# A change to a kernel

A Trainium2 kernel in Tile. Each change is traced through the code before it is run; then its result is given, and at the end why.

## The inputs

From the reference program:

~~~python
D_MODEL = 1024
BATCH = 1
SEQ = 512
DEPTH = 2
CHUNK = 64
Q_BLOCK = 128
PLE_DIM = 256
MLA_HEADS = 4
MLA_NOPE = 64
MLA_ROPE = 32
MLA_V = 64
MLA_Q_RANK = 192
MLA_KV_RANK = 128
ROPE_THETA = 10000.0
DIFF_HEADS = 4
DIFF_QK = 64
DIFF_V = 2 * DIFF_QK
SB_HEADS = 4
SB_D = 64
REL_BUCKETS = 32
REL_MAX_DIST = 128
N_EXPERTS = 16
N_GROUPS = 4
EXPERTS_PER_GROUP = N_EXPERTS // N_GROUPS
TOP_K = 2
D_EXPERT = 512
MLA_IN = MLA_Q_RANK + MLA_KV_RANK + MLA_ROPE
DIFF_IN = 2 * DIFF_HEADS * 2 * DIFF_QK + DIFF_HEADS * DIFF_V
SB_IN = 3 * SB_HEADS * SB_D
D_IN = MLA_IN + DIFF_IN + SB_IN
D_MIX = MLA_HEADS * MLA_V + DIFF_HEADS * DIFF_V + SB_HEADS * SB_D
DEEPNORM_ALPHA = (2 * DEPTH) ** 0.25
DEEPNORM_BETA = (8 * DEPTH) ** -0.25
EPS = 1e-5
NEG_INF = -1e30
kernel_name = "hybrid_chunk_causal_mla_diff_stickbreak_moe"
~~~

The reference program's inputs, by name, type and shape:

~~~text
x: float32 [1, 512, 1024]
p: float32 [2, 1, 512, 256]
positions: int32 [1, 512]
w_in: float32 [2, 1024, 2656]
mla_q_norm: float32 [2, 192]
mla_w_uq: float32 [2, 192, 384]
mla_kv_norm: float32 [2, 128]
mla_w_ukv: float32 [2, 128, 512]
diff_lambda_q1: float32 [2, 64]
diff_lambda_k1: float32 [2, 64]
diff_lambda_q2: float32 [2, 64]
diff_lambda_k2: float32 [2, 64]
diff_subln: float32 [2, 128]
rel_bias: float32 [32, 4]
w_o: float32 [2, 1024, 1024]
ln1_g: float32 [2, 1024]
ln1_b: float32 [2, 1024]
router_w: float32 [1024, 16]
router_b: float32 [16]
w_gate: float32 [2, 16, 1024, 512]
w_up: float32 [2, 16, 1024, 512]
w_down: float32 [2, 16, 512, 1024]
ple_proj: float32 [2, 256, 1024]
ple_gate: float32 [2, 1024, 1024]
ln2_g: float32 [2, 1024]
ln2_b: float32 [2, 1024]
~~~

## The kernel

This version passes the check below. Parts that the changes do not touch are left out, as marked.

~~~python
import math
from contextlib import ExitStack
from fractions import Fraction
import concourse.bass as bass
import concourse.tile as tile
from concourse import mybir
from concourse._compat import with_exitstack
F32 = mybir.dt.float32
F32R = mybir.dt.float32r
BF = mybir.dt.bfloat16
I32 = mybir.dt.int32
U32 = mybir.dt.uint32
AF = mybir.ActivationFunctionType
OP = mybir.AluOpType
AX = mybir.AxisListType
NEG = -1e30
EPS = 1e-5
L, S, D, NT = 2, 512, 1024, 4
NE, DE = 16, 512
ALPHA = (2 * L) ** 0.25
LINE = 640
CAP = 112
B_AT = (1152, 512, 768, 0)
STEPS = [(None, 15), (-90, 14), (-63, 13), (-45, 12), (-31, 11), (-22, 10), (-15, 9), (-11, 8), (-7, 7), (-6, 6),
         (-5, 5), (-4, 4), (-3, 3), (-2, 2), (-1, 1), (0, 0), (1, 17), (2, 18), (3, 19), (4, 20), (5, 21), (6, 22),
         (7, 23), (8, 24), (12, 25), (16, 26), (23, 27), (32, 28), (46, 29), (64, 30), (91, 31)]
C_ID, C_IOTA = 0, 128
C_COL = 256
# ... lines 29 to 31 left out
C_KEEP = C_T8 + 8
C_STRICT, C_CHUNK, C_TRI = C_KEEP, C_KEEP + 128, C_KEEP + 192
C_ALL = C_TRI + 128
# ... lines 35 to 55 left out
TWO_PI = 2 * Fraction("3.14159265358979323846264338327950288419716939937510582")
def parts(x):
    out = []
    for bits in (9, 21, 48):
        v = Fraction(round(x * 2 ** bits), 2 ** bits)
        out.append(float(v))
        x -= v
    return out
def residue(w):
    x = Fraction(2) ** w
    return x - round(x / TWO_PI) * TWO_PI
@with_exitstack
def tile_kernel(ctx, tc, A, out):
    nc = tc.nc
    V, SC, PE, G = nc.vector, nc.scalar, nc.tensor, nc.gpsimd
    f32 = lambda ap: ap.bitcast(F32)
    one = ctx.enter_context(tc.tile_pool(name="one", bufs=1))
    w2 = ctx.enter_context(tc.tile_pool(name="w2", bufs=5))
    w4 = ctx.enter_context(tc.tile_pool(name="w4", bufs=4))
    sm = ctx.enter_context(tc.tile_pool(name="sm", bufs=4))
    ps = ctx.enter_context(tc.tile_pool(name="ps", bufs=2, space=bass.MemoryType.PSUM))
    dr = ctx.enter_context(tc.tile_pool(name="dr", bufs=1, space=bass.MemoryType.DRAM))
    FLEX = (10, 13)
    MRING = [(4, 6), (14, 15), (5, 7)]
    TEMP = 11
    LAST = 8
    TPOS = 3
    SLOTS = [i for i in range(15) if i not in (*FLEX, TEMP, LAST)]
    RA = one.tile([128, len(SLOTS), 2048], F32R, name="RA")
    NRAW = 3
    RAW = one.tile([128, NRAW, 2048], F32, name="RAW")
    VB = one.tile([128, 4096], F32, name="VB")
    CT = one.tile([128, C_KEEP], F32, name="CT")
    IDB = one.tile([128, 128], BF, name="IDB")
    STB = one.tile([128, 128], BF, name="STB")
    CHB = one.tile([128, 64], BF, name="CHB")
    IOB = one.tile([128, 128], BF, name="IOB")
    TRB = one.tile([128, 128], BF, name="TRB")
    ONB = one.tile([128, 128], BF, name="ONB")
    ONF = one.tile([128, 128], F32, name="ONF")
    MLA_FIRST = (3, 2)
    MLA_REST = "a1 a0 n3 n2 n1 t3 l3 n0 t2 l2 t1 l1 t0 l0"
    FETCHED = (("u", 0, 0), ("u", 0, 1), ("d", 0, 0))
    LAST_RING = [(14, 12), (5, 7), (0, 2), (1, 3), (4, 6)]
    ON_POOL = (0,)
    HALF = one.tile([128, 8], F32, name="HALF")
    lnp = ctx.enter_context(tc.tile_pool(name="lnp", bufs=1))
    RW = one.tile([128, 8, 32], F32R, name="RW")
    RB = one.tile([128, 16], F32, name="RB")
    ID = CT[:, C_ID:C_ID + 128]
    col = lambda k: CT[:, k:k + 1]
    bias_d = dr.tile([4, 128, 1280], F32, name="bias_d")
    row_d = dr.tile([4, LINE], F32, name="row_d")
    line_d = dr.tile([4, 128, LINE], F32, name="line_d")
    tab_d = dr.tile([3, 16, 512], F32, name="tab_d")
    h1_d = [dr.tile([S, D], F32, name=f"h1_{i}") for i in range(L)]
    h2_d = [dr.tile([S, D], F32, name=f"h2_{i}") for i in range(L)]
    ov_d = [dr.tile([2, 4, NE, 128], I32, name=f"ov_{i}") for i in range(L)]
    y_d = [dr.tile([S, D], F32, name=f"y_{i}") for i in range(L)]
    def acc(tag="mm"):
        return ps.tile([128, 512], F32, tag=tag, name=tag)
    def trp():
        return ps.tile([128, 4, 128], F32, tag="tr", name="trp")
    def after(later, earlier, wait=mybir.DependencyClass.NoSync):
        for e in earlier:
            tc.add_manual_dep(later.ins, e.ins.name, mybir.DependencyInfo(wait, mybir.DependencyReason.DATA),
                              reason="order")
    def hint(label):
        E = mybir.EngineType
        tc.mark_branch_hint_location(label, "LikelyTaken", engines=[E.PE, E.DVE, E.Activation, E.Pool, E.SP])
    def R(slot, off, n, k=None):
        ap = (RA[:, SLOTS.index(slot)] if slot in SLOTS else state[f"slot{slot}"])[:, off:off + n]
        return ap.rearrange("p (k n) -> p k n", k=k) if k else ap
    def bc(src, n):
        return bass.AP(tensor=src.tensor, offset=src.offset, ap=[[0, 128], [1, n]])
    def column(src, n):
        return bass.AP(tensor=src.tensor, offset=src.offset, ap=[[1, n], [1, 1]])
    k1024 = lambda t: t.rearrange("p (k c) -> p k c", c=1024)
    k512 = lambda t: t.rearrange("p (k c) -> p k c", c=512)
    k256 = lambda t: t.rearrange("p (k c) -> p k c", c=256)
    tsl = lambda t: slice(t * 128, (t + 1) * 128)
    def take(name, dtype, tag="LN"):
        state[name] = lnp.tile([128, 2048], dtype, name=name, tag=tag)
    state = {"ring": [0, 1, 2], "hold": [], "first": [], "copies": [], "log": []}
    take("LN", F32)
    def raw_chunk(pieces, n):
        i = state["ring"].pop(0)
        state["ring"].append(i)
        t = (RAW[:, i] if i < NRAW else state[f"raw{i}"])[:, :n]
        for view, src in pieces:
            d = nc.sync.dma_start(view(t), src)
            state["last_load"] = d
            if state["hold"]:
                after(d, state["hold"], mybir.DependencyClass.Sync)
        return t
    def split(src, hi, lo, scale=None):
        if scale is None:
            return [SC.copy(hi, src), V.tensor_sub(lo, src, f32(hi))]
        return [SC.activation(hi, src, AF.Copy, scale=scale),
                V.scalar_tensor_tensor(lo, src, scale, f32(hi), op0=OP.mult, op1=OP.subtract)]
    def convert(raw, pair, n):
        hi, lo = R(pair[0], 0, n), R(pair[1], 0, n)
        for a in range(0, n, 1024):
            b = min(n, a + 1024)
            cast = SC.copy(hi[:, a:b], raw[:, a:b])
            after(cast, state["copies"])
            state["subs"] = [V.tensor_sub(lo[:, a:b], raw[:, a:b], f32(hi[:, a:b]))]
            after(state["subs"][0], state["first"])
            state["log"].append((cast, state["subs"][0]))
        return hi, lo
    def chunk512(src, pair):
        hi, lo = convert(raw_chunk([(k512, src)], 2048), pair, 2048)
        return k512(hi), k512(lo)
    def mm3(o, sh, sl, mh, ml, start, stop):
        PE.matmul(o, sh, mh, start=start, stop=False)
        PE.matmul(o, sh, ml, start=False, stop=False)
        return PE.matmul(o, sl, mh, start=False, stop=stop)
    HS = (0, 1, 2, 3)
    def hT(part, k):
        return R(HS[2 * part + k // 4], (k % 4) * 512, 512)
    def rows_to_T(row, t, tags=("tr", "tr"), behind=()):
        subs, his = [], []
        for g in range(2):
            p = acc(tags[g]).rearrange("p (j n) -> p j n", j=4)
            for j in range(4):
                after(PE.transpose(p[:, j], row[:, tsl(4 * g + j)], ID), behind)
            hi, lo = [R(HS[2 * i + g], 0, 2048, 4)[:, :, tsl(t)] for i in range(2)]
            done = split(p, hi, lo)
            subs.append(done[1])
            his.append(done[0])
        return subs, his
    def base(t, a=0, b=1024):
        return VB[:, t * 1024 + a:t * 1024 + b]
    VD = VB[:, :2048].rearrange("p (t n) -> p t n", t=4)
    VS = VB[:, 2048:3072].rearrange("p (t n) -> p t n", t=4)
    VM = RAW[:, 2, 1024:].rearrange("p (t n) -> p t n", t=4)
    SC.dma_start(CT, A["consts"][:, :C_KEEP])
    masks = w4.tile([128, C_ALL - C_KEEP], F32, name="masks", tag="w4")
# ... lines 194 to 214 left out
    W_IN = [A["w_in"][l].rearrange("(k p) c -> p k c", p=128) for l in range(L)]
    def first_chunks(l):
        raw = first_raw if l == 0 else raw_chunk([(k256, W_IN[l][:, :, 2400:2656])], 2048)
        hi, lo = convert(raw, (5, 7), 2048)
        return k256(hi), k256(lo)
    def value_chunks(l):
        return [chunk512(W_IN[l][:, 4 * i:4 * i + 4, 1376:1888], ((4, 6), (5, 7))[i]) for i in range(2)]
    def layer_params(l):
        q = G if l == 0 else nc.sync
        gq = sm.tile([128, 4], F32, name="gq", bufs=1)
# ... lines 225 to 230 left out
        lv = w2.tile([128, 4, 64], F32, name="lv", tag="w2")
# ... lines 232 to 234 left out
        le = sm.tile([128, 2], F32, name="le", bufs=1)
# ... lines 236 to 238 left out
    MAGIC = 1.5 * 2.0 ** 23
    def nearest(o, x, unit):
        V.tensor_scalar(o, x, MAGIC * unit, None, op0=OP.add)
        V.tensor_scalar(o, o, -MAGIC * unit, None, op0=OP.add)
    def axpy(o, x, s, y):
        V.scalar_tensor_tensor(o, x, s, y, op0=OP.mult, op1=OP.add)
    def rotary_tables():
        p64 = w2.tile([128, 64], I32, name="p64", tag="w2")
        G.dma_start(p64, bass.AP(tensor=pos.tensor, offset=pos.offset, ap=[[0, 16], [64, 8], [1, 64]]))
        ag = w4.tile([128, 10, 64], F32, name="ag", tag="w4")
        ang, t0, d1, d2, r0, hh, mm_, ll, kk = (ag[:, i] for i in range(9))
        V.tensor_copy(ang, p64)
        V.tensor_scalar(ang, ang, col(K_INV), None, op0=OP.mult)
# ... lines 252 to 264 left out
        V.tensor_scalar(ll, d1, c1[2], None, op0=OP.mult)
# ... lines 266 to 275 left out
        halfpi = sm.tile([128, 1], F32, name="halfpi", bufs=1)
# ... lines 277 to 280 left out
        SC.activation(cos_t, cos_t, AF.Sin, scale=-1.0, bias=halfpi)
# ... lines 282 to 284 left out
    def router_weights():
        rwr = w2.tile([128, 8, 16], F32, name="rwr", tag="w2")
        G.dma_start(rwr, A["router_w"].rearrange("(k p) e -> p k e", p=128))
        split(rwr, RW[:, :, :16], RW[:, :, 16:])
        G.dma_start(RB, bc(A["router_b"], 16))
    def bias_lines():
        relb = sm.tile([32, 4], F32, name="relb", bufs=1)
        G.dma_start(relb, A["rel_bias"])
        oneh = w4.tile([32, LINE], F32, name="oneh", tag="w4")
        G.dma_start(oneh, A["onehot"])
        ln = w4.tile([4, LINE], F32, name="ln", tag="w4")
# ... lines 296 to 303 left out
    def position_flag():
        prow = w2.tile([1, 512], I32, name="prow", tag="w2")
        G.dma_start(prow, bass.AP(tensor=pos.tensor, offset=pos.offset, ap=[[512, 1], [1, 512]]))
        it = w2.tile([1, 512], I32, name="it", tag="w2")
        G.iota(it, pattern=[[-1, 512]], base=0, channel_multiplier=0)
        after(V.tensor_tensor(it, it, prow, op=OP.add), state["first"])
        V.tensor_tensor(it, it, prow[:, 0:1].to_broadcast([1, 512]), op=OP.bitwise_xor)
        df = w2.tile([1, 512], F32, name="df", tag="w2")
        V.tensor_scalar(df, it, 0.0, None, op0=OP.not_equal)
        mxd = sm.tile([1, 1], F32, name="mxd", bufs=1)
        V.tensor_reduce(mxd, df, axis=AX.X, op=OP.max)
        flag = sm.tile([1, 1], I32, name="flag", bufs=1)
        V.tensor_copy(flag, mxd)
        return flag
    def relative_bias(flag):
# ... lines 319 to 324 left out
        with tc.If(odd > 0):
            kf = state["LN"][:, :1024].rearrange("p (a n) -> p a n", a=2)
            rel = state["LN"][:, 1024:].rearrange("p (a n) -> p a n", a=2)
            made = w4.tile([128, 2, 512], F32, name="made", tag="w4")
            sums = [w4.tile([128, 2, 512], F32, name="sums4", tag="w4") for _ in range(2)]
# ... lines 330 to 361 left out
    for l in range(L):
# ... lines 363 to 367 left out
        def project_vd():
            vd = value_chunks(l)
            for t in range(NT):
                p = acc()
                for k in range(8):
                    w = vd[k // 4]
                    mm3(p, hT(0, k)[:, tsl(t)], hT(1, k)[:, tsl(t)], w[0][:, k % 4], w[1][:, k % 4], k == 0, k == 7)
                SC.copy(VD[:, t], p)
# ... lines 376 to 399 left out
        ring = [(4, 6), (5, 7)]
        def turn(ring=ring):
            ring.append(ring.pop(0))
            return ring[-1]
        def in_chunk(ranges, pair=None):
            n = sum(b - a for a, b in ranges)
            pieces, o = [], 0
            for a, b in ranges:
                pieces.append((lambda t, o=o, m=b - a: t.rearrange("p (k c) -> p k c", k=8)[:, :, o:o + m],
                               W_IN[l][:, :, a:b]))
                o += b - a
            hi, lo = convert(raw_chunk(pieces, 8 * n), pair or turn(), 8 * n)
            return (hi.rearrange("p (k c) -> p k c", k=8), lo.rearrange("p (k c) -> p k c", k=8))
        def proj_T(w, c0):
            p = acc()
            for k in range(8):
                mm3(p, w[0][:, k, c0:c0 + 128], w[1][:, k, c0:c0 + 128], hT(0, k), hT(1, k), k == 0, k == 7)
            return p
# ... lines 418 to 431 left out
        def scores_packed(head, qb):
            q, k, kl = head[:3]
            s = acc("s")
            n = max(256, 128 * (qb + 1))
            PE.matmul(s[:, :n], q[:, tsl(qb)], k[:, :n], start=True, stop=False)
            PE.matmul(s[:, :n], q[:, tsl(qb)], kl[:, :n], start=False, stop=False)
            return s
        def scores(qh, ql, kh, kl, qb, rows):
            s = acc("s")
            n = max(256, 128 * (qb + 1))
            mm3(s[:, :n], qh[:rows, tsl(qb)], ql[:rows, tsl(qb)], kh[:rows, :n], kl[:rows, :n], True, False)
            return s
        def to_PT(P, n, eng):
            p = trp()
            for kb in range(n // 128):
                PE.transpose(p[:, kb], P[:, tsl(kb)], ID)
            pt = w2.tile([128, 512], F32, name="pt", tag="w2")
            src = p.rearrange("p a b -> p (a b)")[:, :n]
            (SC.copy if eng is SC else V.tensor_copy)(pt[:, :n], src)
            return pt
        MIX = [[R(s, o + 512 * i, 512) for i in range(2)]
               for s, o in ((14, 0), (14, 1024), (11, 0), (11, 1024), (9, 0), (9, 1024), (8, 0), (8, 1024))]
        sig, exps = [], []
        def attend_sb(j, heads):
            av = acc("av")
            for qb in range(4):
                n = 128 * (qb + 1)
                pts = []
                for o in range(2):
                    s = scores_packed(heads[o], qb)
                    PE.matmul(s[:, n - 128:n], IDB, STB, start=False, stop=True)
                    E = w4.tile([128, 2, 512], F32, name="E", tag="w4")
                    sig.append(SC.activation(E[:, 1, :n], s[:, :n], AF.Sigmoid, scale=-1.0))
                    sig.append(SC.activation(E[:, 0, :n], s[:, :n], AF.Sigmoid))
                    pr = w2.tile([128, 512], F32, name="pr", tag="w2")
# ... lines 467 to 475 left out
        nlam = sm.tile([128, 1], F32, name="nlam", bufs=1)
        def attend_diff(h, heads, pending=None):
            op_ = acc("av").rearrange("p (a b) -> p a b", a=4)
            rz4 = sm.tile([128, 4], F32, name="rz4")
            ss = sm.tile([128, 4], F32, name="ss")
            bias = []
            if h % 2 == 0:
                LN = state["LN"]
                nc.sync.dma_start(LN[:, :1280], bias_d[h])
                bias = [LN[:, B_AT[qb]:B_AT[qb] + 128 * qb + 128] for qb in range(4)]
            else:
                bt = w2.tile([128, 512], F32, name="bt", tag="w2")
                LN = state["LN"]
# ... lines 489 to 491 left out
            for qb in range(4):
# ... lines 493 to 495 left out
                E = w4.tile([128, 2, 512], F32, name="E", tag="w4")
                mx = sm.tile([128, 2], F32, name="mx2")
                z = sm.tile([128, 2], F32, name="z2")
                for m in range(2):
# ... lines 500 to 503 left out
                    nb = sm.tile([128, 1], F32, name="nb2")
                    V.tensor_scalar(nb, mx[:, m:m + 1], -1.0, None, op0=OP.mult)
                    exps.append(SC.activation(E[:, m, :n], E[:, m, :n], AF.Exp, bias=nb, accum_out=z[:, m:m + 1]))
                rz2 = sm.tile([128, 1], F32, name="rz2")
                V.reciprocal(rz2, z[:, 1:2])
                V.reciprocal(rz4[:, qb:qb + 1], z[:, 0:1])
                c = sm.tile([128, 1], F32, name="c")
# ... lines 511 to 515 left out
            on = w2.tile([128, 4, 128], F32, name="on", tag="w2")
            for qb in range(4):
                SC.activation(on[:, qb], op_[:, qb], AF.Square, scale=rz4[:, qb:qb + 1], accum_out=ss[:, qb:qb + 1])
            vs_ = sm.tile([128, 4], F32, name="vs")
            V.tensor_scalar(vs_, ss, 1.0 / 128, EPS, op0=OP.mult, op1=OP.add)
            fs = sm.tile([128, 4], F32, name="fs")
# ... lines 522 to 525 left out
            def finish():
                p = trp()
                for qb in range(4):
                    PE.transpose(p[:, qb], on[:, qb], ID)
                split(p.rearrange("p a b -> p (a b)"), MIX[2 + h][0], MIX[2 + h][1], gq[:, 3:4])
            return finish
        MQK = [[R(h, 512 * i, 512) for i in range(4)] for h in range(4)]
# ... lines 533 to 535 left out
        SWAP = [(i + 16) % 32 for i in range(32)]
        rsq = sm.tile([128, 2, 4], F32, name="rsq", bufs=1)
        m2 = lambda ap: ap.rearrange("p h n -> p (h n)")
        def project_mla():
# ... lines 540 to 543 left out
            sq = w4.tile([128, 2, 512], F32, name="sq", tag="w4")
# ... lines 545 to 549 left out
            ROPE = RAW[:, 2, :1024].rearrange("p (a n) -> p a n", a=2)
# ... lines 551 to 554 left out
            kr = w4.tile([128, 2, 512], F32, name="kr", tag="w4")
# ... lines 556 to 562 left out
            ckg = w2.tile([128, 512], F32, name="ckg", tag="w2")
            SC.activation(ckg, pb, AF.Copy, scale=gq[:, 2:3])
            sqk = w2.tile([128, 512], F32, name="sqk", tag="w2")
            SC.activation(sqk, pb, AF.Square)
            return ROPE, (sq, sqk, ckg)
        def latent_norm(sq, sqk, ckg):
# ... lines 569 to 574 left out
            nv = sm.tile([128, 8], F32, name="nv", bufs=1)
            V.tensor_scalar(nv[:, :4], stp[:, :4], 1.0 / 192, EPS, op0=OP.mult, op1=OP.add)
            V.tensor_scalar(nv[:, 4:], stp[:, 4:8], 1.0 / 128, EPS, op0=OP.mult, op1=OP.add)
            nr = sm.tile([128, 8], F32, name="nr", bufs=1)
# ... lines 579 to 581 left out
            dg = w2.tile([128, 4, 128], F32, name="dg", tag="w2")
# ... lines 583 to 588 left out
        def up_mla(ROPE):
# ... lines 590 to 592 left out
            UN, UR, UKV = [], [], []
# ... lines 594 to 634 left out
        def attend_mla(qb):
            n = 128 * (qb + 1)
            av = acc("av").rearrange("p (j n) -> p j n", j=4)
            for j in range(2):
                pts = []
                for o in range(2):
# ... lines 641 to 643 left out
                    mx = sm.tile([128, 1], F32, name="mx")
                    V.tensor_reduce(mx, s[:, :n], axis=AX.X, op=OP.max)
                    nb = sm.tile([128, 1], F32, name="nb")
                    V.tensor_tensor(nb, mx, rsq[:, 1, qb:qb + 1], op=OP.mult)
                    P = w2.tile([128, 512], F32, name="P", tag="w2")
                    z = sm.tile([128, 1], F32, name="z")
                    exps.append(SC.activation(P[:, :n], s[:, :n], AF.Exp, bias=nb, scale=rsq[:, 0, qb:qb + 1],
                                              accum_out=z))
                    rz = sm.tile([128, 1], F32, name="rz")
# ... lines 653 to 661 left out
        SBQ = lambda j, *a: proj_qk(1888 + 128 * j, 2144 + 128 * j, *a)
        DQ = lambda h, *a: proj_qk(352 + 128 * h, 864 + 128 * h, *a)
        def relative():
            if l > 0:
                return
            relative_bias(flag)
        def zero_sums():
            if l > 0:
                return
            zero = w4.tile([128, 1024], F32, name="zero", tag="w4")
            G.memset(zero, 0.0)
            for i in range(L):
                for t in range(NT):
                    nc.sync.dma_start(y_d[i][tsl(t), :], zero)
# ... lines 676 to 703 left out
        w_o = A["w_o"][l].rearrange("(k p) c -> p k c", p=128)
        h_src = A["x"][0] if l == 0 else h2_d[l - 1]
        def w_o_chunk(ks, half, pair):
            pieces = [(lambda v, i=i: k512(v)[:, i:i + 2], w_o[:, ks[i]:ks[i] + 2, half * 512:(half + 1) * 512])
                      for i in (0, 2)]
            hi, lo = convert(raw_chunk(pieces, 2048), pair, 2048)
            return {k: (k512(hi)[:, i], k512(lo)[:, i]) for i, k in enumerate(ks)}
        def project_o(WO, half, t, ks, scale, total=None):
            p = acc()
            for k in ks:
                mm3(p, MIX[k][0][:, tsl(t)], MIX[k][1][:, tsl(t)], WO[k][0], WO[k][1], k == ks[0], k == ks[-1])
            b = base(t, 512 * half, 512 * half + 512)
            if total is None:
                V.scalar_tensor_tensor(b, b, scale, p, op0=OP.mult, op1=OP.add)
            else:
                V.tensor_tensor_reduce(b, p, b, scale=scale, scalar=0.0, op0=OP.add, op1=OP.add, accum_out=total)
        EARLY, LATE = (6, 7, 2, 3), (4, 5, 0, 1)
        ORDER = "2mrE3u"
        wop, WO = [], []
        todo = [(half, t) for half in range(2) for t in (3, 2, 0, 1)]
        def next_weights():
            WO.append(w_o_chunk(EARLY, len(WO), wop[len(WO)]))
        for c in ORDER:
            if c == "m":
                ROPE, stats = project_mla()
                wop.append(ring[-1])
                finish()
            elif c == "r":
                ups = up_mla(ROPE)
                latent_norm(*stats)
                wop.append(ring[-1])
            elif c == "u":
                up_rest(*ups)
            elif c == "E":
# ... lines 738 to 740 left out
                for i in range(2):
                    half, t = todo.pop(0)
                    project_o(WO[half], half, t, EARLY, ALPHA)
            else:
                finish = attend_diff(int(c), dq[int(c)], finish if c == "2" else None)
        nc.sync.dma_start(state["LN"][:, :1024], bc(A["ln1_g"][l], 1024))
        nc.sync.dma_start(state["LN"][:, 1024:], bc(A["ln1_b"][l], 1024))
# ... lines 748 to 755 left out
        for half, t in todo:
            project_o(WO[half], half, t, EARLY, ALPHA)
        WO = [w_o_chunk(LATE, half, ((4, 6), (10, 13))[half]) for half in range(2)]
        mring = MRING[:]
        prow_ = w4.tile([128, 4, 256], F32, name="prow_", tag="w4")
        nc.sync.dma_start(prow_, A["p"][l, 0].rearrange("(t p) d -> p t d", p=128))
        pT = [[R(12, 512 * (2 * i + kd), 512) for kd in range(2)] for i in range(2)]
        for kd in range(2):
            p = trp()
            for t in range(NT):
                PE.transpose(p[:, t], prow_[:, t, tsl(kd)], ID)
            split(p.rearrange("p a b -> p (a b)"), pT[0][kd], pT[1][kd], 0.5)
        wg = A["ple_gate"][l].rearrange("(k p) c -> p k c", p=128)
        wp = A["ple_proj"][l].rearrange("(k p) c -> p k c", p=128)
        def proj_weights(q, pj=None):
            pr_ = w2.tile([128, 512], F32, name="pr_", tag="w2")
            nc.sync.dma_start(k256(pr_), wp[:, :, q * 256:(q + 1) * 256])
            if pj is None:
                pj = w4.tile([128, 2, 512], F32R, name="pj", tag="w4")
            split(pr_, pj[:, 0], pj[:, 1])
            return [k256(pj[:, i]) for i in range(2)]
        def gate_weights(q, pair):
            src = wg[:, :, q * 256:(q + 1) * 256]
            return [k256(x) for x in convert(raw_chunk([(k256, src)], 2048), pair, 2048)]
        scaled = set()
        def scale_columns(q):
            scaled.add(q)
            for t in range(NT):
                b = base(t, 256 * q, 256 * q + 256)
                SC.activation(b, b, AF.Copy, scale=ALPHA)
        def embed(q, t, g0, pj):
            p = acc("s" if q or t < 2 else "mm")
            for k in range(8):
                mm3(p[:, :256], hT(0, k)[:, tsl(t)], hT(1, k)[:, tsl(t)], g0[0][:, k], g0[1][:, k], k == 0, k == 7)
            for kd in range(2):
                mm3(p[:, 256:], pT[0][kd][:, tsl(t)], pT[1][kd][:, tsl(t)], pj[0][:, kd], pj[1][:, kd],
                    kd == 0, kd == 1)
            th = w2.tile([128, 512], F32, name="th", tag="w2")
            SC.activation(th[:, :256], p[:, :256], AF.Tanh, scale=0.5)
            prod = V.scalar_tensor_tensor(th[:, :256], th[:, :256], 1.0, p[:, 256:], op0=OP.add, op1=OP.mult)
            if q == 0 and t >= 2:
                after(prod, [ohs_made])
            b = base(t, 256 * q, 256 * q + 256)
            if q in scaled:
                return lambda: V.tensor_tensor(b, b, th[:, :256], op=OP.add)
            V.scalar_tensor_tensor(b, b, ALPHA, th[:, :256], op0=OP.mult, op1=OP.add)
        pows, squares = {}, {}
        LN = state["LN"]
        def first_norm(t):
            row = base(t)
            sums = sm.tile([128, 3], F32, name="sums")
            for half in range(2):
                project_o(WO[half], half, t, LATE, 1.0, sums[:, half:half + 1])
            nm = sm.tile([128, 1], F32, name="nm")
            V.tensor_scalar(nm, sums[:, 0:1], sums[:, 1:2], -1.0 / 1024, op0=OP.add, op1=OP.mult)
            sq = RAW[:, 2, :1024]
            squares[t] = SC.activation(sq, row, AF.Square, bias=nm, accum_out=sums[:, 2:3])
            z = w4.tile([128, 1024], F32, name="z", tag="w4")
            V.scalar_tensor_tensor(z, row, nm, LN[:, :1024], op0=OP.add, op1=OP.mult)
            ve = sm.tile([128, 1], F32, name="ve")
            V.tensor_scalar(ve, sums[:, 2:3], 1.0 / 1024, EPS, op0=OP.mult, op1=OP.add)
            rs = sm.tile([128, 1], F32, name="rs")
            pows[t] = G.tensor_tensor(rs, ve, HALF[:, 0:1], op=OP.pow)
            for i in range(2):
                c = slice(512 * i, 512 * i + 512)
                V.scalar_tensor_tensor(row[:, c], z[:, c], rs, LN[:, 1024 + c.start:1024 + c.stop],
                                       op0=OP.mult, op1=OP.add)
            nc.sync.dma_start(h1_d[l][tsl(t), :], row)
        def logits(t):
            for k in range(8):
                PE.matmul(plg[:, t, :32], hT(0, k)[:, tsl(t)], RW[:, k], start=k == 0, stop=False)
                PE.matmul(plg[:, t, :16], hT(1, k)[:, tsl(t)], RW[:, k, :16], start=False, stop=k == 7)
# ... lines 828 to 840 left out
        for e in exps:
            after(e, [lam])
        state["ring"] = [0, 1, 2]
        ew0 = gate_weights(0, (5, 7)), proj_weights(0)
        T4 = lambda n, dt=F32: sm.tile([128, 4, 16], dt, name=n, bufs=1)
        T8 = lambda n, dt=F32: sm.tile([128, 2, 4, 16], dt, name=n, bufs=1)
        sco = T4("sco")
        lgs = sm.tile([128, 4, 32], F32, name="lgs", bufs=1)
        SC.copy(lgs, plg[:, :, :32])
        V.tensor_add(sco, lgs[:, :, :16], lgs[:, :, 16:])
        SC.activation(sco, sco, AF.Exp, scale=-1.0)
        V.tensor_scalar(sco, sco, 1.0, None, op0=OP.add)
        V.reciprocal(sco, sco)
        sel = T4("sel")
        V.tensor_tensor(sel, sco, RB[:, None, :].to_broadcast([128, 4, 16]), op=OP.add)
        g4 = lambda ap: ap.rearrange("p t (g e) -> p (t g) e", g=4)
        pr = w2.tile([128, 16, 6], F32, name="pr6", tag="w2")
        e4 = g4(sel)
# ... lines 859 to 861 left out
        grs = sm.tile([128, 4, 4], F32, name="grs", bufs=1)
        V.tensor_reduce(grs.rearrange("p t g -> p (t g)"), pr, axis=AX.X, op=OP.max)
        fm = sm.tile([128, 4], F32, name="fm")
        V.tensor_reduce(fm, grs, axis=AX.X, op=OP.max)
        key = sm.tile([128, 4, 4], F32, name="key", bufs=2)
        V.tensor_tensor(key, grs, fm[:, :, None].to_broadcast([128, 4, 4]), op=OP.is_equal)
        V.tensor_tensor(key, key, CT[:, None, C_W4:C_W4 + 4].to_broadcast([128, 4, 4]), op=OP.mult)
        fm = sm.tile([128, 4], F32, name="fm")
        V.tensor_reduce(fm, key, axis=AX.X, op=OP.max)
# ... lines 871 to 876 left out
        top = sm.tile([128, 4, 8], F32, name="top", bufs=1)
        tix = sm.tile([128, 4, 8], U32, name="tix", bufs=1)
        for t in range(NT):
            V.max(top[:, t], msk[:, t])
        for t in range(NT):
            V.max_index(tix[:, t], top[:, t], msk[:, t])
        tif = sm.tile([128, 2, 4], F32, name="tif", bufs=1)
        V.tensor_copy(tif, tix[:, :, :2].rearrange("p t c -> p c t"))
        oh = T8("oh")
        c8 = lambda ap: ap.rearrange("p c t e -> p (c t) e")
        V.tensor_tensor(c8(oh), CT[:, None, C_IOTA:C_IOTA + 16].to_broadcast([128, 8, 16]),
                        tif.rearrange("p c t -> p (c t)")[:, :, None].to_broadcast([128, 8, 16]), op=OP.is_equal)
# ... lines 889 to 891 left out
        rkv = prk[:, :64].rearrange("p (t e) -> p t e", t=4)
        for t in range(NT):
            PE.matmul(rkv[:, t], TRB, mb[:, t], start=True, stop=t == 0)
            for u in range(t):
                PE.matmul(rkv[:, t], ONB, mb[:, u], start=False, stop=u == t - 1)
        for t in range(NT):
            PE.matmul(prk[:, 64:80], ONB, mb[:, t], start=t == 0, stop=t == 3)
        B = sm.tile([128, 2, 4, 80], BF, name="B", bufs=1)
# ... lines 900 to 902 left out
        rank = sm.tile([128, 8], F32, name="rank", bufs=1)
        tmp = T8("tmp")
        V.tensor_tensor(tmp, oh, rkv[:, None].to_broadcast([128, 2, 4, 16]), op=OP.mult)
        V.tensor_reduce(rank, c8(tmp), axis=AX.X, op=OP.add)
        def slot_tables(j, name):
            pv = acc("av")
            ohs = w2.tile([128, 8, 128], BF, name="ohs", tag="w2")
            for i in range(8):
                made = V.tensor_scalar(ohs[:, i], IOB, float(CAP + 128 * (j - 1) if j else 0), rank[:, i:i + 1],
                                       op0=OP.add, op1=OP.is_equal)
                for m in range(2):
                    PE.matmul(pv[:, :16], ohs[:, i], c8(B)[:, i, 16 * m:16 * m + 16], start=i + m == 0, stop=i + m == 8)
            ti = sm.tile([128, 16], I32, name=f"ti{name}", bufs=1)
            V.tensor_scalar(ti, pv[:, :16], 1024.0, None, op0=OP.add)
            return ti, made, pv, ohs
        def slot_gates(pv, ohs, name):
            for i in range(8):
                PE.matmul(pv[:, 32:80], ohs[:, i], c8(B)[:, i, 32:], start=i == 0, stop=i == 7)
            vv = sm.tile([128, 48], F32, name="vv", bufs=1)
            SC.copy(vv, pv[:, 32:80])
            gs = sm.tile([128, 16], F32, name=f"gs{name}", bufs=1)
            V.tensor_add(gs, vv[:, :16], vv[:, 16:32])
            V.tensor_add(gs, gs, vv[:, 32:])
            return gs
        def gate_parts(made):
            after(V.tensor_tensor(tmp, oh, sco[:, None].to_broadcast([128, 2, 4, 16]), op=OP.mult), [made])
            gate = sm.tile([128, 2, 4], F32, name="gate", bufs=1)
            g8 = gate.rearrange("p c t -> p (c t)")
            V.tensor_reduce(g8, c8(tmp), axis=AX.X, op=OP.add)
            den = sm.tile([128, 4], F32, name="den", bufs=1)
# ... lines 933 to 935 left out
            for i in range(3):
                gb = sm.tile([128, 8], BF, name="gb", bufs=2)
# ... lines 938 to 944 left out
        cmx = sm.tile([128, 1], F32, name="cmx", bufs=1)
        V.tensor_reduce(cmx, prk[:, 64:80], axis=AX.X, op=OP.max)
        cmi = sm.tile([128, 1], I32, name="cmi", bufs=1)
        V.tensor_copy(cmi, cmx)
        def gather(dst, idx):
            G.indirect_dma_start(out=dst, out_offset=None, in_=h1_d[l],
                                 in_offset=bass.IndirectOffsetOnAxis(ap=idx.bitcast(U32), axis=0),
                                 bounds_check=S - 1, oob_is_err=False)
        def scatter(src, idx, dst):
            G.indirect_dma_start(out=dst, out_offset=bass.IndirectOffsetOnAxis(ap=idx.bitcast(U32), axis=0),
                                 in_=src, in_offset=None, bounds_check=S - 1, oob_is_err=False, compute_op=OP.add)
# ... lines 956 to 958 left out
        def pair_columns(k):
            return slice(256 * (k // 2) + k % 2, 256 * (k // 2 + 1), 2)
        def fetch_tokens(e):
            if e == 0:
                xg = raw_chunk([], 1024)[:CAP]
            else:
                xg = w4.tile([128, 1024], F32, name="xg", tag="w4")[:CAP]
            G.memset(xg, 0.0)
            gather(xg, ti[:CAP, e:e + 1])
            return xg
        def turn_tokens(e, xg):
            xh, xl = [R(8 + e % 2, o, 8 * CAP, 8) for o in (0, 1024)]
            for g in range(2):
                p = trp()
                for jj in range(4):
                    PE.transpose(p[:, jj, :CAP], xg[:, pair_columns(4 * g + jj)], ID[:CAP, :CAP])
                split(p[:, :, :CAP], xh[:, 4 * g:4 * g + 4], xl[:, 4 * g:4 * g + 4])
            return xh, xl
        fetched = {}
        def fetch_chunk(w, e, i):
            src = {"g": wgt, "u": wup, "d": wdn}[w][e]
            return raw_chunk([(k1024, src[:, 2 * i:2 * i + 2])], 2048)
        def expert_chunk(w, e, i):
            if (w, e, i) == ("g", 0, 0):
                state["first"], state["copies"] = [pows[0]], [squares[0]]
            elif (w, e, i) == ("g", 0, 1):
                state["first"], state["copies"] = [pows[0]], [his[-1]]
            elif (w, e, i) == ("u", 0, 1):
                state["first"] = [ohs_made]
            raw = fetched.pop((w, e, i), None)
            hi, lo = convert(fetch_chunk(w, e, i) if raw is None else raw, turn(mring), 2048)
            if e == 0:
                state["first"], state["copies"] = [], []
            return k512(hi), k512(lo)
        def first_matmul(w, e, xs, between=None, chunks=None):
            p = acc(("mm", "av")[e % 2])[:CAP]
            for i in range(2):
                hi, lo = chunks[i] if chunks else expert_chunk(w, e, i)
                for kk_ in range(4):
                    k = 4 * i + kk_
                    made = mm3(p, xs[0][:, k], xs[1][:, k], hi[:, kk_], lo[:, kk_], k == 0, k == 7)
                    if between and k == BETWEEN:
                        between([made])
            return p
        def overflow():
            most = nc.values_load(cmi[0:1, 0:1], min_val=0, max_val=S)
            with tc.If(most > CAP, label=f"over{l}"):
                for j in range(1, 5):
                    to, _, *slots_ = slot_tables(j, "o")
                    go = slot_gates(*slots_, "o")
                    nc.sync.dma_start(ov_d[l][0, j - 1].rearrange("e s -> s e"), to)
                    nc.sync.dma_start(ov_d[l][1, j - 1].rearrange("e s -> s e"), go.bitcast(I32))
                i = state["ring"][0]
                W = (RAW[:, i] if i < NRAW else state[f"raw{i}"]).rearrange("p (k c) -> p k c", k=4)
                W2 = W.rearrange("p k c -> p (k c)").rearrange("p (k c) -> p k c", k=2)
                with tc.For_i(0, NE, 1) as e:
                    for j in range(4):
                        idx = []
                        for i in range(2):
                            ix = sm.tile([128, 1], I32, name=f"ix{i}")
                            nc.sync.dma_start(ix, ov_d[l][i, j, bass.ds(e, 1), :].rearrange("e s -> s e"))
                            idx.append(ix)
                        xg = w4.tile([128, 1024], F32, name="xg", tag="w4")
                        G.memset(xg, 0.0)
                        gather(xg, idx[0])
                        xt = w4.tile([128, 8, 128], F32, name="xt", tag="w4")
                        for g in range(2):
                            p = trp()
                            for jj in range(4):
                                PE.transpose(p[:, jj], xg[:, pair_columns(4 * g + jj)], ID)
                            SC.copy(xt[:, 4 * g:4 * g + 4], p)
                        pgu = []
                        for w in (wgt, wup):
                            p = acc("s")
                            for i in range(2):
                                nc.sync.dma_start(
                                    W2, w[bass.ds(e, 1), :, 2 * i:2 * i + 2].rearrange("e p j c -> (e p) j c"))
                                for k in range(4):
                                    PE.matmul(p, xt[:, 4 * i + k], W[:, k], start=i + k == 0, stop=i + k == 4)
                            pgu.append(p)
                        sg = w2.tile([128, 512], F32, name="sg", tag="w2")
                        SC.activation(sg, pgu[0], AF.Silu)
                        V.tensor_tensor(sg, sg, pgu[1], op=OP.mult)
                        p = trp()
                        for kd in range(4):
                            PE.transpose(p[:, kd], sg[:, tsl(kd)], ID)
                        ht = w2.tile([128, 4, 128], F32, name="ht", tag="w2")
                        SC.copy(ht, p)
                        yt = w4.tile([128, 1024], F32, name="yt", tag="w4")
                        py = [acc("s") for _ in range(2)]
                        for i in range(2):
                            nc.sync.dma_start(W2, wdn[bass.ds(e, 1), :, 2 * i:2 * i + 2].rearrange("e p k c -> (e p) k c"))
                            for half in range(2):
                                for k in range(2):
                                    PE.matmul(py[half], ht[:, 2 * i + k], W2[:, k, half * 512:half * 512 + 512],
                                              start=i + k == 0, stop=i + k == 2)
                        for half in range(2):
                            V.tensor_scalar(yt[:, half * 512:half * 512 + 512], py[half], idx[1].bitcast(F32), None,
                                            op0=OP.mult)
                        scatter(yt, idx[0], y_d[l])
        take("slot15", F32R)
        for i, slot in enumerate(FLEX):
            take(f"raw{NRAW + i}", F32, str(slot))
            state["ring"].append(NRAW + i)
        take(f"raw{NRAW + len(FLEX)}", F32, str(TEMP))
        state["ring"].insert(TPOS, NRAW + len(FLEX))
        BETWEEN = 3
        more = l + 1 < L
        EMBEDS = {2: 1, 6: 2} if more else {2: 1, 6: 2, 10: 3}
        chunks = [expert_chunk("g", 0, i) for i in range(2)]
        xg = fetch_tokens(0)
        for c in FETCHED:
            fetched[c] = fetch_chunk(*c)
        for t in range(NT):
            embed(0, t, *ew0)
        gs = slot_gates(*slots, "")
        overflow()
        xs = turn_tokens(0, xg)
        pg = first_matmul("g", 0, xs, chunks=chunks)
        for e in range(NE):
            sg = w2.tile([128, 512], F32, name="sg", tag="w2")[:CAP]
            SC.activation(sg, pg, AF.Silu)
            xn = turn_tokens(e + 1, fetch_tokens(e + 1)) if e + 1 < NE else None
            pu = first_matmul("u", e, xs)
            V.tensor_tensor(sg, sg, pu, op=OP.mult)
            turned = []
            def turn_hidden(earlier):
                for i in range(2):
                    x = w2.tile([128, 512], F32R, name=f"ht{i}", tag="w2")[:, :4 * CAP]
                    turned.append(x.rearrange("p (k n) -> p k n", k=4))
                p = trp()
                for kd in range(4):
                    after(PE.transpose(p[:, kd, :CAP], sg[:, tsl(kd)], ID[:CAP, :CAP]), earlier)
                return split(p[:, :, :CAP], *turned)
            def ln2_weights():
                take("LN", F32)
                for i, nme in enumerate(("ln2_g", "ln2_b")):
                    d = nc.sync.dma_start(state["LN"][:, 1024 * i:1024 * i + 1024], bc(A[nme][l], 1024))
                    after(d, [state["last_load"]])
            def down(ps_):
                for i in range(2):
                    hi, lo = [x.rearrange("p k c -> p (k c)").rearrange("p (k c) -> p k c", k=2)
                              for x in expert_chunk("d", e, i)]
                    for half, p in enumerate(ps_):
                        c = slice(512 * half, 512 * half + 512)
                        for k in range(2):
                            mm3(p, turned[0][:, 2 * i + k], turned[1][:, 2 * i + k], hi[:, k, c], lo[:, k, c],
                                i + k == 0, i + k == 2)
            def weigh(p, half):
                SC.activation(yt[:, half * 512:(half + 1) * 512], p, AF.Copy, scale=gs[:CAP, e:e + 1])
            if e + 1 == NE:
                take("last", F32R, str(LAST))
                pick = state["slot11"][:, :512] if more else w2.tile([128, 512], F32R, name="pick", tag="w2")
                yh, yl = state["last"][:CAP, :1024], state["last"][:CAP, 1024:]
                for t in range(NT):
                    V.tensor_scalar(pick[:, tsl(t)], CT[:, C_IOTA:C_IOTA + 128], float(128 * t), tok,
                                    op0=OP.add, op1=OP.is_equal)
                if more:
                    ew3 = (gate_weights(3, turn(mring)),
                           proj_weights(3, state["slot11"][:, 512:1536].rearrange("p (a n) -> p a n", a=2)))
                turn_hidden([])
                py = [acc("mm")[:CAP] for _ in range(2)]
                down(py)
                state["ring"] = [i for i in state["ring"] if i < NRAW]
                ln2_weights()
                rows = []
                for t in range(NT):
                    rows.append(w4.tile([128, 1024], F32, name="row", tag="w4"))
                    nc.sync.dma_start(rows[t], y_d[l][tsl(t), :])
                for t in range(NT):
                    after(V.tensor_tensor(base(t), base(t), rows[t], op=OP.add), state["subs"])
                for half in range(2):
                    c = slice(512 * half, 512 * half + 512)
                    split(py[half], yh[:, c], yl[:, c], gs[:CAP, e:e + 1])
            else:
                if e in EMBEDS:
                    q = EMBEDS[e]
                    weights = gate_weights(q, turn(mring)), proj_weights(q)
                    for t in range(NT):
                        embed(q, t, *weights)
                if e == max(EMBEDS):
                    if more:
                        scale_columns(3)
                    else:
                        mring[:] = LAST_RING
                if more and e + 3 == NE:
                    for i, slot in ((NRAW, FLEX[0]), (NRAW + len(FLEX), TEMP)):
                        state["ring"].remove(i)
                        take(f"slot{slot}", F32R, str(slot))
                    at_ = [15 in pair for pair in mring].index(True)
                    mring[at_] = (14, FLEX[0])
                pg = first_matmul("g", e + 1, xn, turn_hidden)
                xs = xn
                yt = w4.tile([128, 1024], F32, name="yt", tag="w4")[:CAP]
                py = [acc("s")[:CAP] for _ in range(2)]
                down(py)
                for half in range(2):
                    weigh(py[half], half)
                scatter(yt, ti[:CAP, e:e + 1], y_d[l])
            if e == NE - 2:
                if more:
                    params = layer_params(l + 1)
                tok = sm.tile([128, 1], F32, name="tok", bufs=1)
                V.tensor_copy(tok, ti[:, NE - 1:])
        LN = state["LN"]
        chain = {}
        def norm_sums(t):
            row = rows[t]
            sums = sm.tile([128, 3], F32, name="sums")
# ... lines 1168 to 1174 left out
            nm = sm.tile([128, 1], F32, name="nm")
# ... lines 1176 to 1178 left out
        def norm_scale(t, row, sums, nm):
            chain["z", t] = V.scalar_tensor_tensor(row, row, nm, LN[:, :1024], op0=OP.add, op1=OP.mult)
            ve = sm.tile([128, 1], F32, name="ve")
            chain["v", t] = V.tensor_scalar(ve, sums[:, 2:3], 1.0 / 1024, EPS, op0=OP.mult, op1=OP.add)
            rs = sm.tile([128, 1], F32, name="rs")
            chain["p", t] = G.tensor_tensor(rs, ve, HALF[:, 0:1], op=OP.pow)
            return rs
# ... lines 1186 to 1198 left out
        at = {}
# ... lines 1200 to 1229 left out
_INS = ['x', 'p', 'positions', 'w_in', 'mla_q_norm', 'mla_w_uq', 'mla_kv_norm', 'mla_w_ukv',
# ... lines 1231 to 1233 left out
def kernel(**inputs):
# ... lines 1235 to 1241 left out
    for name, a in named.items():
        arrays[f"in_{name}_dram"] = a
        args[name] = nc.dram_tensor(f"in_{name}_dram", a.shape, mybir.dt.from_np(a.dtype), kind="ExternalInput").ap()
    res = nc.dram_tensor("out_0_dram", (1, S, D), F32, kind="ExternalOutput").ap()
# ... lines 1246 to 1250 left out
~~~

## The check

Each version is built for the chip and then run in the instruction-level simulator with its race detector on. The run must end, and the outputs must be finite and agree with the reference within bounds. A version can fail by a data race, a semaphore race, a deadlock, NaN or inf, wrong values, a read of memory that it has not written, or a refusal by the build. The simulator fills memory that was never written with NaN and refuses most reads of bytes that still belong to an earlier tile. Tile gives a tile its slot at its first write; tiles of one tag take their slots in the order in which the code first writes them, while other ready work may be reordered; a deadlock over slots is found when the kernel is built.

## Change 1, to the kernel above

~~~diff
--- before.py
+++ after.py
@@ -79,7 +79,6 @@
     MRING = [(4, 6), (14, 15), (5, 7)]
     TEMP = 11
     LAST = 8
-    TPOS = 3
     SLOTS = [i for i in range(15) if i not in (*FLEX, TEMP, LAST)]
     RA = one.tile([128, len(SLOTS), 2048], F32R, name="RA")
     NRAW = 3
@@ -95,7 +94,7 @@
     ONF = one.tile([128, 128], F32, name="ONF")
     MLA_FIRST = (3, 2)
     MLA_REST = "a1 a0 n3 n2 n1 t3 l3 n0 t2 l2 t1 l1 t0 l0"
-    FETCHED = (("u", 0, 0), ("u", 0, 1), ("d", 0, 0))
+    FETCHED = (("u", 0, 0), ("u", 0, 1), ("d", 0, 0), ("d", 0, 1))
     LAST_RING = [(14, 12), (5, 7), (0, 2), (1, 3), (4, 6)]
     ON_POOL = (0,)
     HALF = one.tile([128, 8], F32, name="HALF")
@@ -842,6 +841,7 @@
             after(e, [lam])
         state["ring"] = [0, 1, 2]
         ew0 = gate_weights(0, (5, 7)), proj_weights(0)
+        ew1 = gate_weights(1, FLEX), proj_weights(1)
         T4 = lambda n, dt=F32: sm.tile([128, 4, 16], dt, name=n, bufs=1)
         T8 = lambda n, dt=F32: sm.tile([128, 2, 4, 16], dt, name=n, bufs=1)
         sco = T4("sco")
@@ -959,10 +959,7 @@
         def pair_columns(k):
             return slice(256 * (k // 2) + k % 2, 256 * (k // 2 + 1), 2)
         def fetch_tokens(e):
-            if e == 0:
-                xg = raw_chunk([], 1024)[:CAP]
-            else:
-                xg = w4.tile([128, 1024], F32, name="xg", tag="w4")[:CAP]
+            xg = w4.tile([128, 1024], F32, name="xg", tag="w4")[:CAP]
             G.memset(xg, 0.0)
             gather(xg, ti[:CAP, e:e + 1])
             return xg
@@ -1057,20 +1054,22 @@
                                             op0=OP.mult)
                         scatter(yt, idx[0], y_d[l])
         take("slot15", F32R)
-        for i, slot in enumerate(FLEX):
-            take(f"raw{NRAW + i}", F32, str(slot))
-            state["ring"].append(NRAW + i)
         take(f"raw{NRAW + len(FLEX)}", F32, str(TEMP))
-        state["ring"].insert(TPOS, NRAW + len(FLEX))
+        state["ring"].append(NRAW + len(FLEX))
         BETWEEN = 3
         more = l + 1 < L
-        EMBEDS = {2: 1, 6: 2} if more else {2: 1, 6: 2, 10: 3}
+        EMBEDS = {6: 2} if more else {4: 2, 9: 3}
         chunks = [expert_chunk("g", 0, i) for i in range(2)]
         xg = fetch_tokens(0)
         for c in FETCHED:
             fetched[c] = fetch_chunk(*c)
         for t in range(NT):
             embed(0, t, *ew0)
+        for t in range(NT):
+            embed(1, t, *ew1)
+        for i, slot in enumerate(FLEX):
+            take(f"raw{NRAW + i}", F32, str(slot))
+            state["ring"].insert(i, NRAW + i)
         gs = slot_gates(*slots, "")
         overflow()
         xs = turn_tokens(0, xg)
~~~

### Trace

1. The diff, hunk by hunk.
 - `TPOS` is deleted.
 - `FETCHED` gains `("d", 0, 1)`, one more early load.
 - `ew1 = gate_weights(1, FLEX), proj_weights(1)` is added: one raw chunk, slots 10 and 13, one `w2` and one `w4` tile.
 - `fetch_tokens(0)` takes a `w4` tile instead of a ring entry.
 - The `take` calls for raw3 and raw4 (tags "10" and "13") move behind `embed`; raw5 (tag "11") is now appended.
 - `EMBEDS` becomes `{6: 2}` or `{4: 2, 9: 3}`; four `embed(1, ...)` calls are added.

2. Is `TPOS` still read? Its only printed use was `state["ring"].insert(TPOS, ...)`, replaced by `append`. Closed.

3. Do slots 10 and 13 have a tile when `ew1` converts into them? `R` looks up `state["slot10"]` and `state["slot13"]`. `w_o_chunk(LATE, half, ((4, 6), (10, 13))[half])` already used them in this layer, with all 2048 columns. The raw tiles use other keys, `raw3` and `raw4`. The same live tiles are therefore rewritten; the half-1 reads in `first_norm` are recorded accesses, so the write waits for them. The calls of `first_norm` are in left-out lines, but `SC.copy(lgs, plg...)` needs the logits, which need the normalized rows, and it is written right after. The names hold.

4. The raw ring, with real numbers. Start is [0,1,2]. `ew0` takes 0 and `ew1` takes 1: [2,0,1]. Appending 5 gives [2,0,1,5]. g00 takes 2 and g01 takes 0: [1,5,2,0]. `FETCHED`: u00 takes 1, u01 takes 5, d00 takes 2, d01 takes 0. Each reuse follows an already written conversion: raw 1 by `ew1`, raw 2 by g00, raw 0 by `ew0` and g01. RAW[:, 2] was also `sq` in `first_norm`, an ordinary tracked overwrite. The ring is again [1,5,2,0]; the inserts give [3,4,1,5,2,0]. Expert 0 then pops u00, u01, d00 and d01 from `fetched`, with g10 on 3 and g11 on 4. u10 takes 1, after u00 was converted. No unread chunk is overwritten.

5. Can raw3 take tag "10" while `ew1` needs it? The `take` is now after the `embed(1)` loop, and the first write comes later still. The earlier tile's last readers, the `embed(1)` matmuls, are written before it and wait on nothing that raw3 provides. No cycle.

6. `overflow()` uses `state["ring"][0]`, now 3 and formerly 1. So `W` is raw3, and its first write is the DMA inside `tc.If` and `tc.For_i`. If the branch is skipped, is raw3 read unwritten? The next user is `fetch_chunk("g", 1, 0)`, which writes 128 x 2048 in full before `convert` reads. If the branch is taken, W2 is loaded in full before each matmul group. The remaining worry is a slot wait placed inside a skipped branch. The `w4` tiles made inside that same branch already give slots to later tiles, which poses the same ordering demand; what differs is that raw3 outlives the block. No printed rule forbids that, though none guarantees it either. A residual risk remains.

7. `w4` has four slots. The order is z (four times), pj for `ew0`, pj for `ew1`, then xg. xg lives until `turn_tokens(0, xg)`, behind the overflow block. Inside the block xg, xt and yt need three slots; the two pj tiles end with their embeds before it. That is 1 + 3 = 4, and the next `j` reuses the xg slot after its transposes. It fits without a cycle.

8. `w2` has five slots. `ohs` is held from `slot_tables` to `slot_gates`, now across eight `th` tiles instead of four. Four slots remain and each `th` ends in its own embed. The added `pr_` ends in its split. `after(prod, [ohs_made])` on the third and fourth `th` points backward. Closed.

9. PSUM. `embed(1, t)` uses `acc("s")` for every t because `q` is nonzero. Embeds (0,0), (0,1), (1,0) to (1,3) pass through two "s" banks, each released by its own product. `pv` stays in "av". Each group starts with its own start, `k == 0` for the first and `kd == 0` for the second. The second group in the same bank, `p[:, 256:]`, starts after the first has its last matmul, so clearing the bank's bits leaves finished data alone; the Trainium skill's PSUM page says the bits are cleared and not the data.

10. Columns for q = 1 are outside `scaled`, so `embed` writes ALPHA times base plus the product, once. Layer 0 covers q = 0, 1, 2 and then `ew3`; layer 1 covers 0, 1, 2, 3. `LAST_RING` takes over slots 12 and 0 to 3 at e = 9, after the q = 3 embed has been written. Nothing is doubled or lost.

11. Does losing one `turn(mring)` matter? In layer 0, turns before `ew3` are 2 + 15*6 + 2 = 94 plus the embeds. Formerly that was 96, remainder 0, pair (4,6). Now it is 95, remainder 2, pair (5,7). The down chunks then use (4,6) and (14,10), so `ew3` survives `down`. However `first_chunks` writes (5,7) for the next layer. If that is written before `embed(3, ...)`, `ew3` is lost and values go wrong. The tail is left out. `value_chunks` writes (4,6) and (5,7) as well. `embed(3)` feeds the row sums that the next layer's input needs, so its natural place is ahead of the next layer's weight conversion, but no printed line fixes it.

12. The substitution of (14,15) at e = 13 searches for 15 in the pairs, so it works in any rotation. `ring.remove(3)` and `remove(5)` find their entries. Afterwards only 0, 1, 2 remain, in an order whose later use is left out.

13. Weighing. The slot names, ring, pool tags, banks and column coverage all close. The riskiest new access is the conversion into slots 10 and 13, closed by the `take` calls written after `embed(1)`. Two residual risks are `ew3` now on (5,7), whose next writer is unseen, and raw3's first write inside the branch. The printed lines show no failure, so a pass is forecast.

Verdict before the run: it passes the check (chance of passing: 73 in 100).

### Result

The version deadlocked.

~~~text
DeadlockException: Deadlock detected!
Tile slot11_7224 (needed by I-7509, InstTensorScalarPtr from kernel.py::1113) is waiting for a slot of tag '11' of pool 'lnp' (bufs=1); all of that tag's slots are held by raw5_4316.
Tile xg_4834 (needed by I-4645, BassTileConditionalBlock from kernel.py::1002) is waiting for a slot of tag 'w4' of pool 'w4' (bufs=4); only 1 of that tag's slots is held (by xg_4327), but this control-flow block can't start until as many are free as its body uses.
If the tiles on a line above must be live at the same time, raise bufs= for their tag or give some of them another tag.
  line 1245, in kernel: with tile.TileContext(nc) as tc:
~~~

## Trying a fix

The second line of the message is the root. xg_4327 is expert 0's token tile: change 1 made `fetch_tokens(0)` take it from `w4`, whose pool has four slots, and its readers, the transposes in `turn_tokens(0, xg)`, are written after `overflow()`. The block at line 1002 makes xg, xt and yt for each of four `j`, so it rotates through all four slots and starts only when all are free. Three are free, so step 7's count of 1 + 3 fails. The block waits for xg_4327, whose release lies behind the block. The first line follows: raw5_4316 holds u01, converted only after the block, and slot11_7224 waits for its tag. With xg fetched ahead of the block into one of the four `w4` slots and the block as it is, the repair must end xg before the block. Returning it to the ring would let the fourth early load, d01, overwrite it on raw 1, so the turn moves ahead instead.

~~~diff
--- before.py
+++ after.py
@@ -1072,6 +1072,6 @@
             state["ring"].insert(i, NRAW + i)
         gs = slot_gates(*slots, "")
+        xs = turn_tokens(0, xg)
         overflow()
-        xs = turn_tokens(0, xg)
         pg = first_matmul("g", 0, xs, chunks=chunks)
         for e in range(NE):
~~~

The transposes of expert 0 now precede the block, so xg_4327 frees its `w4` slot and all four can be free. Both "tr" banks are released by the splits, and the block writes neither slot 8 nor its halves `xs`. Risks hidden until now remain: raw3 is first written inside the block and outlives it, and `ew3` sits on (5,7) with its next writer in left-out lines. Neither shows a printed fault, so a pass is more likely than not. Chance of passing: 73 in 100.

The patched version passed the check.

The run confirms that ending expert 0's token tile before the block removes the deadlock and that raw3's first write may stay inside it. Rotating all four `w4` slots is inferred from the message; which branch the run took is not shown, and nothing ran on a chip. The patch cures the fault and keeps every line of the change. It gives up the freedom to run the turn's transposes after the overflow block.

## Why change 1 failed

`with tc.If(most > CAP, label=f"over{l}")` is scheduled as one unit, so its start is judged against what its whole body takes of a tag, here 12 tiles over the four `w4` slots. Because the body needs all four, a tile that holds one of them when the block is due must have a last reader that can run before the block.

Code order denied that: the transposes of `turn_tokens(0, xg)` fill `p = trp()`, and the block's own `trp()` tiles stood earlier in tag "tr". Tiles of one tag are first written in code order, so the reader had to wait for the block.

Before the change `raw_chunk([], 1024)` gave the tokens a part of `RAW`, so they took no `w4` slot. The patched version leaves them in `w4` and puts their "tr" tiles first.

On a chip. The build stops while the instructions are being ordered, so no program exists and nothing reaches a chip.

The trace in hindsight. Step 7 found the place and closed it wrongly: "That is 1 + 3 = 4, and the next `j` reuses the xg slot after its transposes. It fits without a cycle." It counted one trip of `for j in range(4)` and let the block acquire slots as it goes. Step 13 repeats this when it counts the pool tags among what closes.

Step 6 put the block's risk on raw3. The patched version has the same ring, [3,4,1,5,2,0], at that point, and it passed. Step 11's result, pair (5,7) for `ew3`, is right; the patched version keeps that rotation too. Step 12 slips without effect on this result: after `remove(3)` and `remove(5)` raw4 is still in the ring, until the filter `if i < NRAW` at the last expert.

To carry over. When a change makes a pool tile live across a conditional block, compare the slots left free with what the whole body uses of that tag, up to all its slots. If too few are free, check whether the tile's last reader is itself ordered behind the block, by another tag, here "tr", or by any other dependency.
